# A change to a kernel

A Trainium2 kernel in Tile. Each change is traced through the code before it is run; then its result is given, and at the end why.

## The inputs

From the reference program:

~~~python
D_MODEL = 1024
BATCH = 1
SEQ = 1024
DEPTH = 2
DEC_BATCH = 8
DEC_SEQ = 1
PAST_LEN = 1024
PAGE_SIZE = 128
N_MIXERS = 2
N_A = (DEPTH + 1) // 2
N_B = DEPTH // 2
D_RNN = D_MODEL
LRU_BLOCKS = 4
LRU_BW = D_RNN // LRU_BLOCKS
LRU_C = 8.0
CONV_W = 4
N_HEADS = 16
N_KV = 4
GROUP = N_HEADS // N_KV
HEAD_DIM = 64
Q_DIM = N_HEADS * HEAD_DIM
KV_DIM = N_KV * HEAD_DIM
QKV_DIM = Q_DIM + 2 * KV_DIM
WINDOW = 128
BLOCK = WINDOW
D_FF = 4 * D_MODEL
RMS_EPS = 1e-6
NEG_INF = -1e30
kernel_name = "hybrid_rglru_swa_sink_decoder_step"
_drawn_inputs = setup_inputs
def setup_inputs(seed: int = 0) -> dict:
    key = jax.random.key(seed)
    ks = jax.random.split(key, 24)
    f32 = jnp.float32
    w_buf = min(WINDOW, PAST_LEN)
    def nrm(k, shape, scale):
        return jax.random.normal(k, shape, f32) * scale
    u = jax.random.uniform(ks[15], (N_A, D_RNN), f32, minval=0.9, maxval=0.999)
    a_base = u ** (1.0 / LRU_C)
    lam = jnp.log(a_base) - jnp.log1p(-a_base)
    return {
        "x_prompt": nrm(ks[0], (BATCH, SEQ, D_MODEL), 1.0),
        "x_sample": nrm(ks[1], (DEC_BATCH, DEC_SEQ, D_MODEL), 1.0),
        "state_rglru_h": nrm(ks[2], (N_A, DEC_BATCH, D_RNN), 0.5),
        "state_rglru_conv": nrm(ks[3], (N_A, DEC_BATCH, CONV_W - 1, D_RNN), 1.0),
        "cache_swa_k": nrm(ks[4], (N_B, DEC_BATCH, w_buf, N_KV, HEAD_DIM), 1.0),
        "cache_swa_v": nrm(ks[5], (N_B, DEC_BATCH, w_buf, N_KV, HEAD_DIM), 1.0),
        "norm_mix_g": 1.0 + nrm(ks[6], (DEPTH, D_MODEL), 0.02),
        "norm_mlp_g": 1.0 + nrm(ks[7], (DEPTH, D_MODEL), 0.02),
        "lru_w_in": nrm(ks[8], (N_A, D_MODEL, 2 * D_RNN), D_MODEL ** -0.5),
        "lru_conv_w": nrm(ks[9], (N_A, CONV_W, D_RNN), CONV_W ** -0.5),
        "lru_conv_b": nrm(ks[10], (N_A, D_RNN), 0.01),
        "lru_w_a": nrm(ks[11], (N_A, LRU_BLOCKS, LRU_BW, LRU_BW), LRU_BW ** -0.5),
        "lru_b_a": nrm(ks[12], (N_A, D_RNN), 0.01),
        "lru_w_x": nrm(ks[13], (N_A, LRU_BLOCKS, LRU_BW, LRU_BW), LRU_BW ** -0.5),
        "lru_b_x": nrm(ks[14], (N_A, D_RNN), 0.01),
        "lru_lambda": lam,
        "lru_w_out": nrm(ks[16], (N_A, D_RNN, D_MODEL), D_RNN ** -0.5),
        "attn_w_qkv": nrm(ks[17], (N_B, D_MODEL, QKV_DIM), D_MODEL ** -0.5),
        "attn_q_norm": 1.0 + nrm(ks[18], (N_B, HEAD_DIM), 0.02),
        "attn_k_norm": 1.0 + nrm(ks[19], (N_B, HEAD_DIM), 0.02),
        "attn_sinks": nrm(ks[20], (N_B, N_HEADS), 0.5),
        "attn_w_out": nrm(ks[21], (N_B, Q_DIM, D_MODEL), Q_DIM ** -0.5),
        "mlp_w_up": nrm(ks[22], (DEPTH, D_MODEL, D_FF), D_MODEL ** -0.5),
        "mlp_w_down": nrm(ks[23], (DEPTH, D_FF, D_MODEL), 0.7 * D_FF ** -0.5),
    }
def setup_inputs(seed=0):
    import zlib
    import numpy as np
    out = dict(_drawn_inputs(seed))
    spreads = {}
    factors = {'norm_mlp_g': 2.911,
     'lru_b_a': 25.613,
     'lru_b_x': 8.0,
     'attn_q_norm': 45.392,
     'attn_k_norm': 7.856,
     'attn_sinks': 200.0}
    for name, (base, spread) in spreads.items():
        noise = np.random.default_rng([zlib.crc32(name.encode()), seed]).standard_normal(out[name].shape)
        drawn = base * np.exp(spread * noise) if base else spread * noise
        out[name] = __import__('jax').numpy.asarray(drawn.astype(out[name].dtype))
    for name, factor in factors.items():
        out[name] = (out[name] * factor).astype(out[name].dtype)
    return out
~~~

## The kernel

This version passes the check below. Parts that the changes do not touch are left out, as marked.

~~~python
import math
from contextlib import ExitStack
import numpy as np
import concourse.bass as bass
import concourse.tile as tile
from concourse import mybir
from concourse._compat import with_exitstack
F32 = mybir.dt.float32
F32R = mybir.dt.float32r
AF = mybir.ActivationFunctionType
ALU = mybir.AluOpType
PSUM = bass.MemoryType.PSUM
P = 128
D = 1024
M8 = D // P
SEQ = 1024
NS = 8
T = SEQ + NS
CH = T // 3
NCH = 3
DFF = 4096
NB = SEQ // P
HALF = T // 2
NCK = 5
NSP = [14, 15]
CHUNKS = [[range(3 * c, min(3 * c + 3, 14)) for c in range(NCK)],
          [[14, 0, 1]] + [range(3 * c - 1, 3 * c + 2) for c in range(1, NCK)]]
# ... lines 28 to 33 stand in the diff
SLOPES = [2.0 ** (-8.0 * (h + 1) / 16.0) for h in range(16)]
HEAD_PERM = [((2 * (t // 4) + u) * 4 + t % 4) for t in range(8) for u in range(2)]
VEC = {}
_off = 0
for _n, _w in (
    ("g_mix0", 8), ("g_mlp0", 8), ("g_mix1", 8), ("g_mlp1", 8),
    ("cw0", 8), ("cw1", 8), ("cw2", 8), ("cw3", 8), ("cb", 8),
    ("ba", 8), ("bx", 8), ("lam", 8), ("qg", 1), ("kg", 1),
    ("sinks", 16), ("sink_row", 1), ("slope_row", 1), ("eps", 1),
):
# ... lines 44 to 46 left out
C_DIST, C_ID, C_BLK = 0, 256, 384
# ... lines 48 to 51 left out
def trunk(ctx: ExitStack, tc: tile.TileContext, I, O):
    nc = tc.nc
    pe, act, dve, pool, sp = nc.tensor, nc.scalar, nc.vector, nc.gpsimd, nc.sync
    cp = ctx.enter_context(tc.tile_pool(name="cp", bufs=1))
    ap = ctx.enter_context(tc.tile_pool(name="ap", bufs=33))
    wp = ctx.enter_context(tc.tile_pool(name="wp", bufs=12))
    rp = ctx.enter_context(tc.tile_pool(name="rp", bufs=2))
    small = {}
    open_small = ctx.enter_context(ExitStack())
    psum = {}
    open_banks = ctx.enter_context(ExitStack())
    rs = {}
    def swap_banks(name):
# ... lines 65 to 73 stand in the diff
    def nm(s):
        cnt[0] += 1
        return f"{s}{cnt[0]}"
    def A(s="a"):
# ... lines 78 to 85 stand in the diff
    def B(tag=None):
        if tag is None:
            tag = ring[turn[0] % len(ring)]
            turn[0] += 1
        return psum["pool"].tile([P, 512], F32, tag=tag, bufs=BANKS[tag], name=nm("b" + tag))
    def DB(tag):
        return psum["pool"].tile([P, 1024], F32, tag="D" + tag, bufs=2 if tag == "G" else 1, name=nm("bD"))
    def quarters(x):
        return x.rearrange("p (b c) -> p b c", b=2)
    def inner(d):
        return quarters(d)[:, :, 0:QT]
# ... lines 97 to 103 stand in the diff
    vec = cp.tile([P, NVEC], F32, name="vec")
    aux = cp.tile([P, CH], F32, name="aux")
    act.dma_start(vec, I["vec"])
    ident = con[:, C_ID:C_ID + P]
    blk = con[:, C_BLK:C_BLK + P]
    distM = con[:, C_DIST:C_DIST + 256]
    def V(n, m=0):
        o, _ = VEC[n]
        return vec[:, o + m:o + m + 1]
    def VV(n):
        o, w = VEC[n]
        return vec[:, o:o + w]
    eps = V("eps")
    raws = []
    def fetch(n):
        while len(raws) < min(n, len(units)):
            name, j, src, _ = units[len(raws)]
            direct = name[:2] != "dn" or j < 2
            if not direct and small["kind"] != "q":
                break
            if not direct:
                raws.append(small["pool"].tile([P, RQ], F32, tag="Q", name=nm("raw")))
            elif name[:2] == "ds" and j >= 2:
                raws.append(A("raw"))
            else:
                raws.append(rp.tile([P, D], F32, tag="R", name=nm("raw")))
            with ExitStack() as s:
                if name[:2] == "ds":
                    s.enter_context(tc.issue_after(last[("ds" if j else "dn") + name[2:]]))
                if name in ("k", "q") and j == 0:
                    s.enter_context(tc.issue_after(last["ds0"]))
                ins = sp.dma_start(raws[-1][:, 0:src.shape[1]], src).ins
                if j == 34 or name[:2] == "ds":
                    last[name] = ins
    def split_unit(raw, alloc, eng, parts=1):
        hi, lo = alloc("wh"), alloc("wl")
        for q in range(parts):
            sl = slice(q * D // parts, (q + 1) * D // parts)
            act.copy(r_(hi[:, sl]), raw[:, sl])
            eng.tensor_tensor(r_(lo[:, sl]), raw[:, sl], hi[:, sl], ALU.subtract)
        return hi, lo
# ... lines 145 to 156 left out
    for layer in range(2):
        add_units(f"up{layer}", I["w_up"][layer], 2 * NPAIR, lambda j: None)
        for b in range(4 * NCK):
            for j in range(2):
                units.append((f"dn{layer}", 2 * b + j, I[f"w_dn{layer}"][2 * b + j][:, 0:2 * P * len(CHUNKS[layer][b // 4])], None))
        add_units(f"ds{layer}", I[f"w_dn{layer}"][8 * NCK:], 2 * (NPAIR - NSP[layer]), lambda j: W)
        if layer == 0:
# ... lines 164 to 167 left out
    index = {(n, j): k for k, (n, j, _, _) in enumerate(units)}
    nloaded = [0]
    def ensure(k):
        while nloaded[0] <= min(k, len(units) - 1):
            n, j, _, alloc = units[nloaded[0]]
            fetch(nloaded[0] + (4 if n[:2] == "dn" else 2))
# ... lines 174 to 178 left out
    def unit(n, j, ahead=2):
        k = index[(n, j)]
        for _ in range(ahead):
            if k + 1 < len(units) and units[k + 1][3] is not None:
                k += 1
        ensure(k)
        return loaded.pop((n, j))
# ... lines 186 to 188 left out
    def mm_steps(outs, w, xs, chunks, col=lambda k: k * P, ks=None):
        nk = len(xs)
        for k in ks or range(nk):
            for a, (wt, xt) in enumerate(passes(w if isinstance(w, tuple) else w[k], xs[k])):
                for o, c in zip(outs, chunks):
                    last["mm"] = pe.matmul(o, lhsT=r_(wt[:, col(k):col(k) + P]), rhs=r_(xt[:, cs(c)]),
                                           start=(k == 0 and a == 0), stop=(k == nk - 1 and a == 2)).ins
            yield
    def run(steps):
        for _ in steps:
            pass
    def mm_group(*args, **kw):
        run(mm_steps(*args, **kw))
    def banks3(tag=None):
        return [B(tag)[:, :CH] for _ in range(NCH)]
    def proj(w, xs, **kw):
        for c in range(NCH):
            o = B()[:, :CH]
# ... lines 207 to 217 stand in the diff
        eng.tensor_tensor(r_(lo[:, sl]), src, hi[:, sl], ALU.subtract)
    def block_sums(ps, s, w):
        hi, lo = S("shi"), S("slo")
        act.copy(r_(hi), s)
        dve.tensor_tensor(r_(lo), s, hi, ALU.subtract)
        pe.matmul(ps, lhsT=r_(w), rhs=r_(hi), start=True, stop=False)
        pe.matmul(ps, lhsT=r_(w), rhs=r_(lo), start=False, stop=True)
    class SumSq:
        def __init__(self, eng=dve):
            self.eng = eng
            self.last = None
            self.parts = []
        def add(self, x, m):
            s = S("sq")
            sq = act.activation(s, x, AF.Square).ins
            if m in (0, M8 - 1) or (m == M8 // 2 and self.eng is not dve):
                self.parts.append(s)
            else:
                eng = self.eng if m < M8 // 2 else dve
                self.last = eng.tensor_tensor(self.parts[-1], self.parts[-1], s, ALU.add).ins
            return sq, self.last
        def total(self, ps):
            s = self.parts[0]
            for x in self.parts[1:]:
                dve.tensor_tensor(s, s, x, ALU.add)
            block_sums(ps, s, ones)
    def rstd_m2(ps, out=None):
        r0, q = S("r0"), S("q")
        act.activation(q, ps, AF.Ln, bias=eps)
        act.activation(r0, q, AF.Exp, scale=-0.5)
        last["rstd"] = act.activation(q, r0, AF.Square).ins
        dve.scalar_tensor_tensor(q, ps, eps, q, ALU.add, ALU.mult)
        out = r0 if out is None else out
        dve.scalar_tensor_tensor(out, q, -3.0, r0, ALU.add, ALU.mult)
        return out
    def token_factors(ssq, out=None):
        ps = B("N")[:, :CH]
        with tc.high_priority():
            ssq.total(ps)
            return rstd_m2(ps, out)
    def norm_chunk(ssq, xs, gname, hs, c, engs=(dve, dve)):
        r = token_factors(ssq)
        for m in range(M8):
            t = S("t")
            dve.scalar_tensor_tensor(t, xs[m][:, cs(c)], V(gname, m), r, ALU.mult, ALU.mult)
            split_act_dve(hs[m][0], hs[m][1], t, cs(c), engs[m % 2])
    def pin_tables():
        tc.keep_in_program_order(act.preload_act_table_set("natural_log_exp_and_others"))
    def down_steps(w, srcs, xs, gname, hs, before=None, after=None, col=lambda m, k: k * P, early=0):
        for c in range(NCH):
            ssq = SumSq() if gname else None
            held = []
            if c == 0 and early:
                held = banks3("P")
                for m in range(3):
                    before(m, -1)
                    yield from mm_steps([held[m]], w(m), srcs, [c], col=lambda k: col(m, k), ks=range(early))
            for m in range(M8):
                if before:
                    before(m, c)
                o, ks = (held[m], range(early, M8)) if m < len(held) else (B("P" if held and m == 3 else None)[:, :CH], None)
                yield from mm_steps([o], w(m), srcs, [c], col=lambda k: col(m, k), ks=ks)
                dve.tensor_tensor(xs[m][:, cs(c)], o, xs[m][:, cs(c)], ALU.add)
                if after:
                    after(m, c)
                if gname:
                    with tc.high_priority():
                        ssq.add(xs[m][:, cs(c)], m)
            if gname:
                norm_chunk(ssq, xs, gname, hs, c)
    def entry_steps(w, srcs, xs, gname, r, spill, before, after, early=0):
        stats = []
        for c in range(NCH):
            ssq = SumSq()
            held = []
            if c == 0 and early:
                held = banks3("P")
                for m in range(3):
                    before(m, -1)
                    yield from mm_steps([held[m]], w(m), srcs, [c], ks=range(early))
            for m in range(M8):
                if m == 4 and stats:
                    factors(stats.pop(), B("N"))
                before(m, c)
                o, ks = (held[m], range(early, M8)) if m < len(held) else (B("P" if held and m == 3 else None)[:, :CH], None)
                yield from mm_steps([o], w(m), srcs, [c], ks=ks)
                x, y = xs[m][:, cs(c)], S("y")
                dve.tensor_tensor(y, o, x, ALU.add)
                act.dma_start(spill[m][:, cs(c)], y)
                ssq.add(y, m)
                act.activation(x, y, AF.Copy, scale=V(gname, m))
                if c == NCH - 1:
                    after(m)
            stats.append((ssq, r[:, cs(c)]))
        rs["late"] = stats.pop()
    def factors(stat, ps):
        ssq, out = stat
        ssq.total(ps[:, :CH])
        rstd_m2(ps[:, :CH], out)
    def out_proj(name, srcs, xsrc, gname, r, spill, **kw):
        xs, ws = [], []
        def need(n):
            while len(ws) < n:
                m = len(ws)
                ws.append(unit(name, m, 0))
                xs.append(A("x"))
                sp.dma_start(xs[m], xsrc[m])
        rs["tok"] = xs
        return xs, need, entry_steps(lambda m: ws[m], srcs, xs, gname, r, spill, **kw)
    H0, H1 = slice(0, HALF), slice(HALF, T)
    def op_of(src, alloc, n):
        t = alloc("op")
        act.copy(r_(t[:, 0:n]), src)
        dve.tensor_tensor(r_(t[:, n:2 * n]), src, t[:, 0:n], ALU.subtract)
        return t[:, 0:n], t[:, n:2 * n]
    def op_at(hi, lo):
        act.copy(r_(hi), lo)
        dve.tensor_tensor(r_(lo), lo, hi, ALU.subtract)
        return hi, lo
    class TokenOps:
        def __init__(self, xs):
            self.pairs = [(xs[2 * j], xs[2 * j + 1]) for j in range(4)]
# ... lines 340 to 343 left out
        def early(self, m):
# ... lines 345 to 350 left out
            if m % 2 == 0:
                dve.tensor_tensor(e[:, H0], e[:, H1], e[:, H0], ALU.subtract)
            else:
                dve.tensor_tensor(e[:, H1], o[:, H1], e[:, H1], ALU.subtract)
# ... lines 355 to 362 left out
        def T2(self, e, o, j):
            dve.tensor_tensor(e[:, H1], o[:, H1], e[:, H0], ALU.subtract)
# ... lines 365 to 367 left out
        def T4(self, e, o, j):
            dve.tensor_tensor(o[:, H0], o[:, H0], e[:, H1], ALU.subtract)
# ... lines 370 to 383 left out
    class PairWeights:
# ... lines 385 to 422 left out
        def take(self, n):
            kind, q, i = PROG[n]
            k = (kind, q), BY[i][0]
            self.build(self.builds.index(k) + 1)
            return self.ops.pop(k)
# ... lines 428 to 434 left out
    def product(d, first, w, xs):
        n = len(xs)
        for j, (xh, xl) in enumerate(xs):
            for a, (wt, xt) in enumerate(((w[0], xh), (w[0], xl), (w[1], xh))):
                for b in range(2):
                    ins = pe.matmul(d[:, 512 * b:512 * b + QT], lhsT=r_(wt[:, j * P:j * P + P]),
                                    rhs=r_(xt[:, QT * b:QT * b + QT]),
# ... lines 442 to 452 left out
    PLACE = {n: slice(k * HALF, (k + 1) * HALF) for k, n in enumerate(("B11", "T3", "B21", "B22", "T1", "T2", "T4"))}
    class Ahead:
        def __init__(self, layer):
            self.sums = hsum[layer]
            self.chunks = CHUNKS[layer]
            self.left = {c: [(BY[i][1], p) for i in ORDER for p in ks if p != KEPT[layer]] for c, ks in enumerate(self.chunks)}
# ... lines 459 to 461 left out
        def fetch(self, c, upto, step):
            done = self.count[c] - len(self.left[c])
            for _ in range(max(0, min(upto - done, len(self.left[c])))):
                name, p = self.left[c].pop(0)
                self.raw.append((step, c, name, load(self.sums[p][:, PLACE[name]], HALF)))
        def split(self, step):
            with tc.issue_after(last["copy"]):
                while self.raw and self.raw[0][0] <= step - 4:
                    _, c, name, t = self.raw.pop(0)
                    self.ops[c][name].append(op_at(*t))
    def sums_of(e, o, to):
        t = small["pool"].tile([P, T], F32, tag="U", name=nm("ts"))
# ... lines 474 to 476 left out
        yield
        dve.tensor_tensor(t[:, H0], e[:, H1], e[:, H0], ALU.subtract)
        dve.tensor_tensor(e[:, H1], o[:, H1], e[:, H1], ALU.subtract)
        dve.tensor_tensor(t[:, H1], o[:, H1], t[:, H0], ALU.subtract)
        yield
        put(0, e)
        put(4, t)
        dve.tensor_tensor(o[:, H0], o[:, H0], t[:, H1], ALU.subtract)
        yield
        put(6, o[:, H0])
    def sums_kept(e, o, ops):
        t = small["pool"].tile([P, T], F32, tag="U", name=nm("ts"))
        def put(name, src):
            ops[name].append(op_of(src, A, HALF))
        dve.tensor_tensor(t[:, H0], e[:, H1], e[:, H0], ALU.subtract)
        dve.tensor_tensor(t[:, H1], o[:, H1], t[:, H0], ALU.subtract)
        yield
        put("T2", t[:, H1])
        yield
        put("T1", t[:, H0])
        put("B21", o[:, H0])
        dve.tensor_tensor(o[:, H0], o[:, H0], t[:, H1], ALU.subtract)
        yield
        put("B11", e[:, H0])
        dve.tensor_tensor(e[:, H1], o[:, H1], e[:, H1], ALU.subtract)
        put("T3", e[:, H1])
        yield
# ... lines 504 to 506 left out
    def mlp_products(layer, tok, pw, r, spill, acc, gnext, after):
        ahead = Ahead(layer)
        nsp, rest = NSP[layer], 2 * (NPAIR - NSP[layer])
        hs, raw = [], []
        xs = xd
        xs[:] = [None] * M8
        st, stores = {}, []
        def last_tile(k):
            lo, hi = A("hdl"), A("hdh")
            pool.dma_start(lo, hid[layer][k])
            return hi, lo
        for n, (kind, q, i) in enumerate(PROG):
# ... lines 519 to 522 left out
            if n == 6:
                factors(rs.pop("late"), DB("Y"))
                swap_small(f"u{layer}", 3)
            if (kind, q, i) == ("up", nsp, 5 if nsp < NPAIR - 1 else 7):
                swap_small(f"q{layer}", 4)
                if nsp == NPAIR - 1:
                    fetch(len(raws) + 2)
            wt = pw.take(n)
            first = up and q < 2
            final = (kind, q) in LASTS
            if i == 1:
                st[q] = {2: DB("X" if first and q == 1 else "Y"), "g": DB("G"), "e": A("he"), "o": A("ho")}
            z = st[q]
# ... lines 536 to 539 left out
            with ExitStack() as s:
                if final and i != 1:
                    s.enter_context(tc.issue_after(last["product"]))
                last["product"] = product(d, alone, wt, (tok if up else ahead).ops[x] if up else ahead.ops[q // 4][x])
# ... lines 544 to 549 left out
            if i == 2:
                dve.tensor_tensor(e0, inner(d), e0, ALU.add)
            elif i == 5:
                dve.tensor_tensor(o1, inner(z[7]), o1, ALU.add)
            if i == (3 if final else 5) and 3 in z:
                dve.tensor_tensor(e1, g, e1, ALU.add)
            elif i == 4:
                dve.tensor_tensor(o0, inner(d), o0, ALU.add)
            ready = {4: "o", 3: "" if alone and not final else "e", 5: "e" if 3 in z else ""}.get(i, "")
            if ready and up:
                t = z[ready]
                dve.scalar_tensor_tensor(t, t, 0.0, r, ALU.min, ALU.mult)
                act.activation(t, t, AF.Square)
                if q >= nsp:
                    act.dma_start(hid[layer][2 * (q - nsp) + (ready == "o")], t)
            elif ready:
                m, t = 2 * (q % 4) + (ready == "o"), z[ready]
                if q < 4 * NCK - 4:
                    pool.dma_start(acc[m], t, accum_op=ALU.add)
                else:
                    pool.dma_start(t, acc[m], accum_op=ALU.add)
                    xs[m] = t
            if i == (4 if 3 in z else 3):
                if up and q == KEPT[layer]:
                    stores.append(sums_kept(e, o, ahead.ops[0]))
                elif up and q < nsp:
                    stores.append(sums_of(e, o, hsum[layer][q]))
                del st[q]
# ... lines 578 to 580 left out
            if up and q == NPAIR - 1:
                k = ORDER.index(i)
                ahead.fetch(0, (3 if KEPT[layer] is None else 2) * (k + 1), n)
                ahead.split(n)
            elif not up:
                c, k = q // 4, 7 * (q % 4) + ORDER.index(i)
                ahead.split(n)
                if c + 1 < NCK:
                    ahead.fetch(c + 1, 8 * k // 20 if k <= 20 else 8 + 3 * (k - 20), n)
                else:
                    if k < rest:
                        raw.append(last_tile(k))
                    if k in (11, 15, 19, 23) and raw:
# ... lines 594 to 600 stand in the diff
        return hn
    def attention(hs):
        qg = cp.tile([P, 1], F32, name="qg")
# ... lines 604 to 610 stand in the diff
        qrow = aux[:, 0:P]
        qblk = qrow.rearrange("p (n t u i) -> p n t u i", n=NS, t=2, u=2)
# ... lines 613 to 618 stand in the diff
            act.copy(x, o)
            return s, x
        def qk_norm(sx, gcol):
            s, x = sx
            st = B("N")[:, :CH]
            pe.matmul(st, lhsT=blk, rhs=s, start=True, stop=True)
            r = rstd_m2(st)
            dve.scalar_tensor_tensor(x, x, gcol, r, ALU.mult, ALU.mult)
            return x
        kst = {}
        qs = {}
        lower, upper = slice(0, P // 2), slice(P // 2, P)
        def parts(x):
            hi = S("hi")
# ... lines 633 to 652 stand in the diff
            k = qk_norm(sx, kg[:, 0:1])
            if c == 2:
                o = 2 * CH
                kout = S("kout")
                pool.tensor_copy(kout[:, :P], k[:, SEQ - P - o:SEQ - o])
                sp.dma_start(O["k"][p], kout[:, :P])
                pool.tensor_copy(ks[:, p, :], k[:, SEQ - o:T - o])
            for n, x in enumerate(parts(k)):
                for u, own in enumerate((lower, upper)):
# ... lines 662 to 676 stand in the diff
                yield
            done.add(tag)
        v_tiles = [(W("vh"), W("vl")) for _ in range(2)]
        vnew = tc.dram_tile([2, D], F32, name="vnew")
        def vblk(b, p):
            h = b // 4
            o = (b % 4) * 256 + p * P
            return [x[:, o:o + P] for x in v_tiles[h]]
        def v_proj():
            w = [unit("v", 0, 1), unit("v", 1, 1)]
            def mms(o, sl):
                n = 0
                for k in range(M8):
                    wh, wl = w[k // 4]
                    xh, xl = hs[k]
                    ws = slice((k % 4) * 256, (k % 4) * 256 + 256)
                    for xt, wt in ((xh, wh), (xh, wl), (xl, wh)):
                        pe.matmul(o, lhsT=r_(xt[:, sl]), rhs=r_(wt[:, ws]), start=(n == 0), stop=(n == 3 * M8 - 1))
                        n += 1
            for b2 in range(NB // 2):
                ps = B("S")
                for j in range(2):
                    b = 2 * b2 + j
                    mms(ps[:, j * 256:j * 256 + 256], slice(b * P, b * P + P))
                hi, lo = v_tiles[b2 // 2]
                d = slice((b2 % 2) * 512, (b2 % 2) * 512 + 512)
                act.copy(r_(hi[:, d]), ps)
                dve.tensor_tensor(r_(lo[:, d]), ps, hi[:, d], ALU.subtract)
                if b2 == 3:
                    vo = S("vo")
                    act.copy(vo[:, :256], ps[:, 256:512])
                    sp.dma_start(O["v"], vo[:, :256])
            ps = B("T")
            mms(ps[:NS, :256], slice(SEQ, T))
            vo = S("vo")
            act.copy(vo[:NS, :256], ps[:NS, :256])
            sp.dma_start(vnew.rearrange("h (n j) -> (h n) j", n=4), vo[:NS, :256])
        bias2 = A("bias")
        ses = [W("se"), W("se")]
        ses = [x[:, h * 514:h * 514 + 514].rearrange("p (u k) -> p u k", u=2) for x in ses for h in range(2)]
        outs = {}
        ohl = {}
        STEPS = [(t, b) for t in range(6) for b in range(NB)]
        STEPS += [(t, b) for t, lo, up in ((6, 0, 4), (7, 0, 4), (6, 4, 8), (7, 4, 8)) for b in range(lo, up)]
        J7 = STEPS.index((7, 3)) + 2
        osm = aux[:, 2 * P:2 * P + 8 * NS].rearrange("p (t n) -> p t n", t=8)
        live = {}
# ... lines 724 to 752 stand in the diff
            for u in range(2):
                e = se[:, u, 256 - n:256]
                pool.tensor_scalar(e, e, dn[:, 2 + u:3 + u], 0.0, ALU.mult, ALU.add)
        def stage_b(j):
            b = STEPS[j][1]
            se, pt = ses[j % 4], B("T")
            first = 1 if b == 0 else 0
            for h in range(first, 2):
                for u in range(2):
                    pe.transpose(pt[:, h * 256 + u * P:h * 256 + u * P + P], se[:, u, h * P:h * P + P], ident)
            pw = W("pt")
            hi, lo = pw[:, 0:512], pw[:, 512:1024]
            d = slice(256 * first, 512)
            act.copy(r_(hi[:, d]), pt[:, d])
            dve.tensor_tensor(r_(lo[:, d]), pt[:, d], hi[:, d], ALU.subtract)
            live["pt", j] = (hi, lo)
        def stage_c(j):
# ... lines 770 to 773 left out
            if b % 2 == 0:
                live["o"] = B("O")
            op = live["o"]
            hi, lo = live.pop(("pt", j))
# ... lines 778 to 780 left out
            for h in range(first, 2):
                vh, vl = vblk(b - 1 + h, p)
                d = slice(h * 256, h * 256 + 256)
                for x, y in ((vh, hi), (vh, lo), (vl, hi)):
                    pe.matmul(o, lhsT=r_(x), rhs=r_(y[:, d]), start=(n == 0), stop=(n == 3 * (2 - first) - 1))
                    n += 1
            if b % 2 == 1:
                dst = slice((b - 1) * P, (b + 1) * P)
                for u in range(2):
                    h = slice(64 * u, 64 * u + 64)
# ... lines 791 to 794 left out
                    else:
                        last["o"] = act.copy(r_(d[0]), src).ins
                        dve.tensor_tensor(r_(d[1]), src, d[0], ALU.subtract)
        kc, vc, zs = [], [], []
        def load_cache():
            z = S("z")
            sp.dma_start(z[:, 129:257], I["dist_s"])
            zs.append(z)
            for p in range(2):
                kt = A("kc")
                kv = kt[:, :D].rearrange("p (n j) -> p n j", n=NS)
                sp.dma_start(kv[:, :, 0:127], I["k_cache"][p])
                dve.tensor_copy(kv[:, :, 127], ks[:, p, :])
                sp.dma_start(O["ks"][p], kt[:, :D])
                kc.append(kv)
            for h in range(2):
                vt = A("vc")
                vv = vt[:, :D].rearrange("p (n j) -> p n j", n=4)
                for part in (slice(0, 112), slice(112, 127)):
                    sp.dma_start(vv[part], I["v_cache"][part, 4 * h:4 * h + 4, :])
                sp.dma_start(vt[127:128, :D], vnew[h:h + 1, :])
# ... lines 816 to 822 stand in the diff
                    pe.matmul(st[:, o:o + 8], lhsT=kc[p][:, n, :], rhs=qblk[:, n, p, :, :].rearrange("p u i -> p (u i)"),
                              start=True, stop=True)
                    yield
            sb = S("ssb")
            dve.tensor_copy(sb[:, :P], st[:, :P])
# ... lines 828 to 837 stand in the diff
            dve.reciprocal(dd[:, 1:2], dd[:, 1:2])
            dve.tensor_scalar(e[:, 0:P], e[:, 0:P], dd[:, 1:2], None, ALU.mult)
            st3 = B("N")
            pe.transpose(st3[:, :P], e[:, :P], ident)
            dve.tensor_copy(sb[:, P:2 * P], st3[:, :P])
            yield from range(8)
            st4 = B("N")
            for n in range(NS):
                for p in range(2):
                    o = n * 16 + p * 8
                    pe.matmul(st4[:, o:o + 8], lhsT=vc[n // 4][:, n % 4, p * P:p * P + P], rhs=sb[:, P + o:P + o + 8],
                              start=True, stop=True)
                    yield
            dve.tensor_copy(sb[:, :P], st4[:, :P])
            sv = sb[:, :P].rearrange("p (n q u i) -> p n q u i", n=NS, q=2, u=2)
            for t in range(8):
                p, i = divmod(t, 4)
                for u in range(2):
                    h = slice(64 * u, 64 * u + 64)
# ... lines 857 to 869 stand in the diff
            split_act_dve(ohl[t][0], ohl[t][1], outs[t][:, sl], sl)
        def between(m, c):
            if c < 0 or (m, c) == (3, 0):
                need(m + 1)
            if m >= 4 and c == 0:
                need(min(m + 2, M8))
            if (m, c) == (6, 0):
                load_cache()
            if (m, c) == (1, 1):
                side.append(samples())
            if (m, c) == (0, 2):
                for t in range(8):
                    split_act_dve(ohl[t][0], ohl[t][1], osm[:, t, :], slice(SEQ, T))
        side = []
        fill = filler()
        def take(n):
            for _ in range(n):
                next(fill, None)
        NJ = 8 * NB
        AHEAD, T0, T1, TF, J0, TA, TB, EK = 2, 24, 7, 4.35, 50, 3, 4, 6
        take(T0)
        for j in range(AHEAD):
            stage_a(j)
            take(T1)
        took = 0
        for j in range(NJ):
            if j + AHEAD < NJ:
                while ("q", STEPS[j + AHEAD][0]) not in done:
                    take(1)
# ... lines 899 to 902 left out
            take(n // 2)
            stage_b(j)
            take(n - n // 2)
# ... lines 906 to 911 left out
            if J0 <= j < J0 + 6:
                split_o(j - J0, cs(0))
            if J0 <= j < J0 + 8 and (j - J0) % 2:
                ensure(index["wo1", (j - J0) // 2])
            if j == J0 + 5:
# ... lines 917 to 919 left out
                xs, need, fill = out_proj("wo1", srcs, spill, "g_mlp1", r1, spill1, before=between, after=ahead(1), early=EK)
        take(32 - took)
        stage_c(NJ - 1)
        for t in range(6):
            with tc.issue_after(last["o"]):
                split_o(t, slice(CH, SEQ))
# ... lines 926 to 928 left out
        return xs
    warm, wo = S("warm"), B("N")
# ... lines 931 to 933 left out
    xs = [A("x") for _ in range(M8)]
# ... lines 935 to 941 left out
    def put_x(eng, ms, c):
        for m in ms:
            queue(eng, eng.dma_start, xs[m][:, cs(c)], I["xT"][m][:, cs(c)])
    def put_w(q):
        queue(sp, sp.dma_start, raws[q // 2][:, 512 * (q % 2):512 * (q % 2) + 512], I["w_first"][q])
    put_x(act, (1, 2, 3), 0)
    put_x(sp, (0,), 0)
    put_w(0)
    put_w(1)
    put_x(sp, (4, 5), 0)
    put_w(2)
    put_x(sp, (6, 7), 0)
    put_w(3)
    with tc.issue_after(order[sp]):
        fetch(4)
    for c in (1, 2):
        put_x(sp, range(M8), c)
    order.pop(act)
    pin_tables()
    act.copy(r_(ones), ones)
    hs = [(A("hh"), A("hl")) for _ in range(M8)]
    gw = 4 * M8
    dve.tensor_scalar(vec[:, :gw], vec[:, :gw], -0.5, None, ALU.mult)
    sp8 = cp.tile([P, M8], F32, name="sp8")
    nsp8 = cp.tile([P, M8], F32, name="nsp8")
    soft = S("soft")
    lam, with_e, with_z = VV("lam"), soft[:, 0:M8], soft[:, M8:2 * M8]
    act.activation(with_e, lam, AF.Abs)
    act.activation(with_e, with_e, AF.Exp, scale=-1.0)
    pool.tensor_scalar(with_z, with_e, 1.0, 2.0, ALU.mult, ALU.add)
    dve.reciprocal(with_z, with_z)
    pool.tensor_tensor(with_z, with_z, with_e, ALU.mult)
    pool.tensor_tensor(with_e, with_z, with_z, ALU.mult)
    pool.tensor_scalar(sp8, with_e, 1.0 / 19.0, 1.0 / 17.0, ALU.mult, ALU.add)
    for k in range(7, -1, -1):
        pool.tensor_tensor(sp8, sp8, with_e, ALU.mult)
        pool.tensor_scalar(sp8, sp8, 1.0, 1.0 / (2 * k + 1), ALU.mult, ALU.add)
    pool.tensor_tensor(sp8, sp8, with_z, ALU.mult)
    pool.tensor_scalar(sp8, sp8, 16.0, 0.0, ALU.mult, ALU.add)
    pool.tensor_scalar(with_e, lam, -8.0, 0.0, ALU.mult, ALU.max)
    pool.tensor_tensor(sp8, sp8, with_e, ALU.add)
    pool.tensor_scalar(nsp8, sp8, -1.0, 0.0, ALU.mult, ALU.add)
    rx = A("rt")
    def tokens(c, ms):
        for m in ms:
            x, (hi, lo), g = xs[m][:, cs(c)], hs[m], V("g_mix0", m)
            queue(act, act.activation, r_(hi[:, cs(c)]), x, AF.Copy, scale=g)
            queue(dve, dve.scalar_tensor_tensor, r_(lo[:, cs(c)]), x, g, hi[:, cs(c)], ALU.mult, ALU.subtract)
    def squares(c):
        ssq = SumSq()
        with tc.issue_after(order[act]), tc.issue_after(order[dve]):
            for m in range(M8):
                sq, add = ssq.add(xs[m][:, cs(c)], m)
                order[act], order[dve] = sq, add or order[dve]
        return ssq
    def factor(ssq, c):
        with tc.issue_after(last["mm"]):
            token_factors(ssq, rx[:, cs(c)])
    queue(sp, sp.dma_start, con, I["con"])
    cst = cp.tile([P, M8, 3, NS], F32, name="cst")
    pre = aux[:, 2 * P:2 * P + M8 * NS].rearrange("p (m n) -> p m n", m=M8)
    tap = S("tap")[:, :M8 * NS].rearrange("p (m n) -> p m n", m=M8)
    queue(sp, sp.dma_start, cst, I["conv_state"])
    h0 = cp.tile([P, M8, NS], F32, name="h0")
    queue(sp, sp.dma_start, h0, I["h_state"])
    sp.dma_start(O["conv"][:, :, 3:19].rearrange("p m (k n) -> p m k n", k=2), cst[:, :, 1:3, :])
    for k in range(3):
        wk = VV(f"cw{k}").unsqueeze(2).broadcast_to([P, M8, NS])
        pool.tensor_tensor(tap if k else pre, cst[:, :, k, :], wk, ALU.mult)
        if k:
            pool.tensor_tensor(pre, pre, tap, ALU.add)
# ... lines 1013 to 1023 left out
    def conv(m):
# ... lines 1025 to 1031 left out
        hi, lo = A("xch"), A("xcl")
# ... lines 1033 to 1038 left out
    def xr_first():
        wf = [tuple(W("w") for _ in range(2)) for _ in range(2)]
        first = [wf[k // 4] for k in range(M8)]
        at = [lambda k, u=u: k // 2 % 2 * 512 + u * 256 + k % 2 * P for u in range(2)]
        ws = [first, first]
        nloaded[0] = 2
        pair = [B()[:, :CH] for _ in range(2)]
        for q in range(4):
            tokens(0, (2 * q,))
            sl = slice(512 * (q % 2), 512 * (q % 2) + 512)
            hi, lo = wf[q // 2]
# ... lines 1050 to 1126 left out
    def gate_out(m):
# ... lines 1128 to 1133 left out
        hi, lo = A("goh"), A("gol")
# ... lines 1135 to 1156 left out
    xs, need, steps = out_proj("wo0", gl, I["xT"], "g_mlp0", r0, spill0, before=lambda m, c: need(m + 1), after=ahead(0))
# ... lines 1158 to 1160 left out
    hs = mlp(0, r0, spill0, "g_mix1", keep)
# ... lines 1162 to 1201 left out
def _layout(a):
# ... lines 1203 to 1222 left out
    cols = lambda v: v.reshape(M8, P).T
# ... lines 1224 to 1233 left out
    put("qg", np.tile(f("attn_q_norm")[0], 2)[:, None])
# ... lines 1235 to 1237 left out
    heads = np.array([(2 * p + u) * 4 + i for n in range(NS) for p in range(2) for u in range(2) for i in range(4)])
# ... lines 1239 to 1249 left out
def _build(arrays):
    import concourse.bacc as bacc
    nc = bacc.Bacc("TRN2", target_bir_lowering=False, num_devices=1)
    I = {n: nc.dram_tensor(n, a.shape, mybir.dt.from_np(a.dtype), kind="ExternalInput").ap() for n, a in arrays.items()}
# ... lines 1254 to 1277 left out
~~~

## The check

Each version is built for the chip and then run in the instruction-level simulator with its race detector on. The run must end, and the outputs must be finite and agree with the reference within bounds. A version can fail by a data race, a semaphore race, a deadlock, NaN or inf, wrong values, a read of memory that it has not written, or a refusal by the build. The simulator fills memory that was never written with NaN and refuses most reads of bytes that still belong to an earlier tile. Tile gives a tile its slot at its first write; tiles of one tag take their slots in the order in which the code first writes them, while other ready work may be reordered; a deadlock over slots is found when the kernel is built.

## Change 1, to the kernel above

~~~diff
--- before.py
+++ after.py
@@ -28,6 +28,8 @@
 KEPT = [None, 14]
 RQ = 2 * P * 3
 QT = T // 4
+KCOLS = [slice(c * CH, (c + 1) * CH) for c in range(NCH)]
+QCOLS = [slice(0, 3 * P), slice(3 * P, 6 * P), slice(6 * P, T)]
 NPAIR = DFF // (2 * P)
 EPS = 1e-6
 MASKED = 256.0 * 1e30
@@ -65,9 +67,10 @@
         open_banks.close()
         psum["pool"] = open_banks.enter_context(tc.tile_pool(name=name, bufs=8, space=PSUM, reuse_waits="tile"))
     swap_banks("p0")
-    def swap_small(name, bufs):
+    def swap_small(name, bufs, width=CH):
         open_small.close()
         small["kind"] = name[0]
+        small["width"] = width
         small["pool"] = open_small.enter_context(tc.tile_pool(name=name, bufs=bufs, reuse_waits="tile"))
     swap_small("s0", 9)
     cnt = [0]
@@ -78,8 +81,9 @@
         return ap.tile([P, T], F32, tag="A", name=nm(s))
     def W(s="w"):
         return wp.tile([P, T], F32, tag="W", name=nm(s))
-    def S(s="s"):
-        return small["pool"].tile([P, CH], F32, tag="S", name=nm(s))
+    def S(s="s", n=CH):
+        t = small["pool"].tile([P, small["width"]], F32, tag="S", name=nm(s))
+        return t if n == small["width"] else t[:, :n]
     BANKS = {"N": 1, "P": 3, "S": 2, "T": 1, "O": 1}
     ring = ["P", "P", "P", "S", "S", "T", "O"]
     turn = [0]
@@ -97,7 +101,7 @@
     def r_(x):
         return x.bitcast(F32R)
     def cs(c):
-        return slice(c * CH, (c + 1) * CH)
+        return c if isinstance(c, slice) else slice(c * CH, (c + 1) * CH)
     con = cp.tile([P, NCONST], F32, name="con")
     ones = cp.tile([P, P], F32, name="ones")
     pool.memset(ones, 1.0 / D)
@@ -207,11 +211,12 @@
             mm_group([o], w, xs, [c], **kw)
             yield c, o
     last = {}
-    def proj_many(ws, xs, evac):
+    def proj_many(ws, xs, evac, cols):
         for c in range(NCH):
             for i, w in enumerate(ws):
-                o = B()[:, :CH]
-                mm_group([o], w, xs, [c])
+                sl = cols[i][c]
+                o = B()[:, :sl.stop - sl.start]
+                mm_group([o], w, xs, [sl])
                 evac(i, c, o)
     def split_act_dve(hi, lo, src, sl, eng=dve):
         act.copy(r_(hi[:, sl]), src)
@@ -594,7 +599,7 @@
                         with tc.issue_after(last["copy"]):
                             hs.append(op_at(*raw.pop(0)))
         swap_banks(f"pd{layer}")
-        swap_small(f"s{layer + 1}", 9)
+        swap_small(f"s{layer + 1}", *((9,) if layer else (8, QCOLS[0].stop)))
         ws = [unit(f"ds{layer}", j, min(2, rest - 1 - j)) for j in range(rest)]
         hn = [(A("hh"), A("hl")) for _ in range(M8)] if gnext else None
         run(down_steps(lambda m: ws, hs, xs, gnext, hn, after=after, col=lambda m, k: m * P))
@@ -604,7 +609,7 @@
         kg = cp.tile([P, 1], F32, name="kg")
         nsink = cp.tile([P, 16], F32, name="nsink")
         nsink_row = cp.tile([P, 1], F32, name="nsink_row")
-        dve.tensor_scalar(qg, V("qg"), -0.0625, None, ALU.mult)
+        dve.tensor_scalar(qg, V("qg"), 0.0625, None, ALU.mult)
         dve.tensor_scalar(kg, V("kg"), -0.5, None, ALU.mult)
         dve.tensor_scalar(nsink, VV("sinks"), -1.0, None, ALU.mult)
         dve.tensor_scalar(nsink_row, V("sink_row"), -1.0, None, ALU.mult)
@@ -613,6 +618,8 @@
         pool.memset(qrow, 0.0)
         ks = aux[:, P:P + 2 * NS].rearrange("p (t n) -> p t n", t=2)
         den = [cp.tile([P, 4], F32, name=f"den{i}") for i in range(4)]
+        fac = [cp.tile([P, 6 * NB], F32, name=f"fac{i}") for i in range(3)]
+        halves = blk[:, 0:P:P // 2]
         def take_out(o):
             s, x = S("sq"), S("x")
             act.activation(s, o, AF.Square)
@@ -633,20 +640,42 @@
             act.copy(r_(hi), x)
             dve.tensor_tensor(r_(x), x, hi, ALU.subtract)
             return hi, x
-        def q_evac(t, c, sx):
+        def factors_of(y, x, st, q):
+            act.activation(q, st, AF.Ln, bias=eps)
+            act.activation(y, q, AF.Exp, scale=-0.5)
+            act.activation(q, y, AF.Square)
+            dve.scalar_tensor_tensor(q, st, eps, q, ALU.add, ALU.mult)
+            dve.scalar_tensor_tensor(y, q, -3.0, y, ALU.add, ALU.mult)
+            dve.scalar_tensor_tensor(x, st, eps, y, ALU.add, ALU.mult)
+        def q_take(t, c, ps):
             p, i = divmod(t, 4)
+            sl = QCOLS[c]
+            n = sl.stop - sl.start
             if c == 0:
                 qs[t] = (A("q0"), A("q1"))
-            q = qk_norm(sx, qg[:, 0:1])
+            s, hi, lo = S("sq", n), S("hi", n), S("lo", n)
+            act.activation(s, ps, AF.Square)
+            act.activation(r_(hi), ps, AF.Identity, scale=qg[:, 0:1])
+            dve.scalar_tensor_tensor(r_(lo), ps, qg[:, 0:1], hi, ALU.mult, ALU.subtract)
             if c == 2:
-                o = 2 * CH
                 for u in range(2):
                     h = slice(64 * u, 64 * u + 64)
-                    pool.tensor_copy(qblk[h, :, p, u, i], q[h, SEQ - o:T - o])
-            hi, lo = parts(q)
+                    dve.tensor_copy(qblk[h, :, p, u, i], ps[h, SEQ - sl.start:T - sl.start])
             for u, (own, other) in enumerate(((lower, upper), (upper, lower))):
-                sp.dma_start(qs[t][u][own, cs(c)], hi[own, :])
-                sp.dma_start(qs[t][u][other, cs(c)], lo[own, :])
+                sp.dma_start(qs[t][u][own, sl], hi[own, :])
+                sp.dma_start(qs[t][u][other, sl], lo[own, :])
+            return s
+        stq = {}
+        def q_stats(t, c, s):
+            if c == 0:
+                stq[t] = B("N")[:, :2 * NB]
+            for b in range(3 * c, min(3 * c + 3, NB)):
+                pe.matmul(stq[t][:, 2 * b:2 * b + 2], lhsT=s[:, (b - 3 * c) * P:(b - 3 * c) * P + P], rhs=halves, start=True, stop=True)
+            if c == 2:
+                factors_of(*(fac[t % 3][:, 2 * NB * k:2 * NB * k + 2 * NB] if k < 2 else stq.pop(t) if k == 2 else
+                             fac[t % 3][:, 4 * NB:6 * NB] for k in range(4)))
+        def q_evac(t, c, ps):
+            q_stats(t, c, q_take(t, c, ps))
         def k_evac(p, c, sx):
             if c == 0:
                 kst[p] = [(A("kh"), A("kl")) for _ in range(2)]
@@ -662,15 +691,15 @@
                     for half in (lower, upper):
                         sp.dma_start(kst[p][u][n][half, cs(c)], x[own, :])
         done = {("q", 0), ("k", 0)}
-        def proj_steps(tag, w, evac):
-            ps = banks3("P")
+        def proj_steps(tag, w, cols, take, evac):
+            ps = [B("P")[:, :sl.stop - sl.start] for sl in cols]
             for k in range(M8):
                 for a, (wt, xt) in enumerate(passes(w, hs[k])):
-                    for c in range(NCH):
-                        pe.matmul(ps[c], lhsT=r_(wt[:, k * P:k * P + P]), rhs=r_(xt[:, cs(c)]),
+                    for c, sl in enumerate(cols):
+                        pe.matmul(ps[c], lhsT=r_(wt[:, k * P:k * P + P]), rhs=r_(xt[:, sl]),
                                   start=(k == 0 and a == 0), stop=(k == M8 - 1 and a == 2))
                     yield
-            sx = [take_out(o) for o in ps]
+            sx = [take(c, o) for c, o in enumerate(ps)]
             yield
             for c in range(NCH):
                 evac(c, sx[c])
@@ -724,29 +753,28 @@
         def heads(t):
             p, i = divmod(t, 4)
             return [(2 * p + u) * 4 + i for u in range(2)]
-        def bias_of(t):
-            for u, hd in enumerate(heads(t)):
-                o = (t % 2) * 512 + u * 256
-                pool.tensor_scalar(bias2[:, o:o + 256], distM, -SLOPES[hd], 0.0, ALU.mult, ALU.add)
         def stage_a(j):
             t, b = STEPS[j]
             p, i = divmod(t, 4)
-            if b == 0:
-                bias_of(t)
             se, dn, s = ses[j % 4], den[j % 4], B("S")
             hd = heads(t)
-            pool.tensor_copy(se[:, :, 256], nsink[:, hd[0]:hd[1] + 1:4])
             k0 = max(b - 1, 0) * P
             n = P if b == 0 else 2 * P
+            f = fac[t % 3]
+            for u in range(2):
+                o = (j % 2) * 512 + u * 256
+                pool.tensor_scalar(bias2[:, o + 256 - n:o + 256], distM[:, 256 - n:256], f[:, 2 * NB + 2 * b + u:2 * NB + 2 * b + u + 1],
+                                   0.25 * SLOPES[hd[u]], ALU.mult, ALU.mult)
+            pool.tensor_copy(se[:, :, 256], nsink[:, hd[0]:hd[1] + 1:4])
             for u in range(2):
                 for a, y in enumerate(kst[p][u]):
                     pe.matmul(s[:, u * 256:u * 256 + 256], lhsT=r_(qs[t][u][:, b * P:b * P + P]), rhs=r_(y[:, k0:k0 + 256]),
                               start=(a == 0), stop=(a == 1))
             for u in range(2):
-                o = (t % 2) * 512 + u * 256 + 256
+                o = (j % 2) * 512 + u * 256 + 256
                 dve.tensor_tensor_reduce(
                     se[:, u, 256 - n:256], s[:, u * 256:u * 256 + n], bias2[:, o - n:o],
-                    scale=-1.0, scalar=nsink[:, hd[u]:hd[u] + 1], op0=ALU.add, op1=ALU.min, accum_out=dn[:, u:u + 1])
+                    scale=f[:, 2 * b + u:2 * b + u + 1], scalar=nsink[:, hd[u]:hd[u] + 1], op0=ALU.add, op1=ALU.min, accum_out=dn[:, u:u + 1])
                 act.activation(se[:, u, 256 - n:257], se[:, u, 256 - n:257], AF.Exp, scale=-1.0,
                                bias=dn[:, u:u + 1], accum_out=dn[:, 2 + u:3 + u])
             dve.reciprocal(dn[:, 2:4], dn[:, 2:4])
@@ -816,7 +844,16 @@
                 sp.dma_start(O["vs"][h], vt[:, :D])
                 vc.append(vv)
         def samples():
+            sq, qn = S("sq"), S("qn")
+            dve.tensor_tensor(sq[:, :P], qrow, qrow, ALU.mult)
+            dve.tensor_scalar(qn[:, :P], qrow, qg[:, 0:1], None, ALU.mult)
+            qblk = qn[:, :P].rearrange("p (n t u i) -> p n t u i", n=NS, t=2, u=2)
+            dd = cp.tile([P, 5], F32, name="dd")
             st = B("N")
+            for u in range(2):
+                pe.matmul(st[:, P:P + 1], lhsT=sq[:, :P], rhs=halves[:, u:u + 1], start=u == 0, stop=u == 1)
+            factors_of(dd[:, 2:3], dd[:, 3:4], st[:, P:P + 1], dd[:, 4:5])
+            dve.tensor_scalar(dd[:, 3:4], dd[:, 3:4], -0.25, None, ALU.mult)
             for n in range(NS):
                 for p in range(2):
                     o = n * 16 + p * 8
@@ -828,10 +865,9 @@
             st2 = B("N")
             pe.transpose(st2[:, :P], sb[:, :P], ident)
             z = zs[0]
-            dve.tensor_scalar(z[:, 129:257], z[:, 129:257], V("slope_row"), None, ALU.mult)
+            dve.tensor_scalar(z[:, 129:257], z[:, 129:257], V("slope_row"), dd[:, 3:4], ALU.mult, ALU.mult)
             dve.tensor_copy(z[:, 128:129], nsink_row)
-            dd = cp.tile([P, 2], F32, name="dd")
-            dve.tensor_tensor_reduce(z[:, 0:P], st2[:, :P], z[:, 129:257], scale=-1.0, scalar=nsink_row[:, 0:1],
+            dve.tensor_tensor_reduce(z[:, 0:P], st2[:, :P], z[:, 129:257], scale=dd[:, 2:3], scalar=nsink_row[:, 0:1],
                                      op0=ALU.add, op1=ALU.min, accum_out=dd[:, 0:1])
             e = S("e")
             act.activation(e[:, 0:P + 1], z[:, 0:P + 1], AF.Exp, scale=-1.0, bias=dd[:, 0:1], accum_out=dd[:, 1:2])
@@ -857,13 +893,14 @@
                     dve.tensor_copy(osm[h, t, :], sv[h, :, p, u, i])
         with tc.issue_after(last["copy"]):
             wk, wq = unit("k", 0, 1), unit("q", 0, 1)
-        proj_many([wk, wq], hs, lambda i, c, o: (q_evac if i else k_evac)(0, c, take_out(o)))
+        proj_many([wk, wq], hs, lambda i, c, o: q_evac(0, c, o) if i else k_evac(0, c, take_out(o)), (KCOLS, QCOLS))
         v_proj()
         def filler():
             for t in range(1, 8):
                 if t == 4:
-                    yield from proj_steps(("k", 1), unit("k", 1, 1), lambda *a: k_evac(1, *a))
-                yield from proj_steps(("q", t), unit("q", t, 1 if t < 7 else 0), lambda *a, t=t: q_evac(t, *a))
+                    yield from proj_steps(("k", 1), unit("k", 1, 1), KCOLS, lambda c, o: take_out(o), lambda *a: k_evac(1, *a))
+                yield from proj_steps(("q", t), unit("q", t, 1 if t < 7 else 0), QCOLS, lambda *a, t=t: q_take(t, *a),
+                                      lambda *a, t=t: q_stats(t, *a))
         def split_o(t, sl):
             if t not in ohl:
                 ohl[t] = (A("oh"), A("ol"))
~~~

### Trace

1. Hunks in order.
- `KCOLS` has widths 344, 344, 344. `QCOLS` is 0:384, 384:768, 768:1032.
- `swap_small` takes a width, and `S` takes `n` and slices.
- `cs` passes slices through. `proj_many` takes columns per weight, with banks from the `B()` ring.
- Pool `s1` becomes 8 slots of 384 floats.
- `qg` changes sign.
- New `fac[0..2]` of [128, 48] in `cp`, and `halves`, columns 0 and 64 of `blk`.
- `factors_of`, `q_take`, `q_stats` are new. `stq[t]` takes tag "N" at c=0 and is read at c=2.
- `proj_steps` takes `cols` and `take`, on tag "P".
- `bias_of` is removed. `bias2` is written per step at `(j % 2) * 512`, and `scale` becomes an AP.
- `samples` gains `sq`, `qn`, a five-column `dd` and column 128 of its "N" bank.
- The calls to `proj_many` and `proj_steps` pass the new arguments.

2. SBUF space, bytes per partition.
- `ap` 33×4128 = 136224, `wp` 12×4128 = 49536, `rp` 2×4096 = 8192.
- The largest small pool stays 12384 (`s0` 9×1376, `u` 3×4128). `s1` falls to 8×1536 = 12288.
- Printed `cp` tiles, at 32-byte padding and with `con` taken as 512 columns: 2048+512+480+1376+64+768+256+64+64+32+128+32 = 5824.
- Before: 212160. `fac` adds 576, giving 212736 against about 212,800.
- `NCONST` and any further `cp` tiles are in lines left out. The printed total fits with under 100 bytes to spare.

3. Do the signs agree?
- `rstd_m2` yields −2r, so the old q was x·(−0.0625g)(−2r) = 0.125·g·r·x. The old `se` was −s + slope·dist.
- The new product s' uses 0.0625·g·x. `factors_of` gives y = −2r and x = (st+eps)·y = −2/r.
- y·s' = −s, and y·dist·x·0.25·slope = slope·dist, because y·x = 4. The expression equals the old one.
- The argument generator passes `fac[:, 0:16]`, `fac[:, 16:32]`, `stq`, `fac[:, 32:48]`. `stage_a` reads `2*b+u` and `16+2*b+u`, which are those columns.

4. `q_stats` shapes. c=0 covers b=0..2, c=1 covers b=3..5, c=2 covers b=6,7. The last `lhsT` columns are 128:256 of a 264-wide `s`. All 16 columns of `stq` are written before `factors_of`. Each matmul has `start=True, stop=True`. The Trainium skill, PSUM — Partial Sum Buffer, states that such a matmul clears bits over the bank and leaves the data, so earlier columns survive.

5. `q_take` operands. The `qblk` copy reads `ps[h, 256:264]`, inside width 264. It moved from `pool` to `dve`, which can read PSUM. `scalar_tensor_tensor` has one PSUM tensor input. The unnormalised q lands in `qrow`, whose other half stays zero from `pool.memset`.

6. How long is tag "N" held in `proj_many`? `BANKS["N"]` is 1, and `B` passes `bufs=BANKS[tag]`. The loop runs `c` outside and `[wk, wq]` inside, so the code order is:
- c=0, k: `qk_norm` writes `st = B("N")`, `rstd_m2` reads it, and the slot is freed.
- c=0, q: `stq[0] = B("N")`, first written for b=0. Its last readers are in `factors_of` at c=2.
- c=1, k: `take_out` writes "S" tiles `sq` and `x`. `qk_norm` asks for a new "N" tile. `rstd_m2` makes the "S" tiles `r0` and `q`, and `q` is first written by `act.activation(q, ps, AF.Ln, bias=eps)` from that new `st`.
- c=1, q: `q_take` writes `S("sq", n)`, and `q_stats` reads it into `stq[0][:, 6:12]`.

7. Can the scheduler run the q work ahead of the blocked k work?
- `st` of k, c=1 gets the only "N" slot once `stq[0]` is released.
- That release needs the `q_stats(0, 1)` and `q_stats(0, 2)` matmuls, which read the `sq` tiles of `q_take`.
- Those tiles carry tag "S". Tiles of one tag are first written in code order, so `sq` of q, c=1 comes after `q` and `r0` of k, c=1.
- That `q` tile is first written from `st` of k, c=1.
- The chain closes on itself: `st`(k,1) → release of `stq[0]` → `sq`(q,1) → `q`(k,1) → `st`(k,1).
In the old code every "N" tile of `proj_many` was read out inside the `qk_norm` call that made it, so no such overlap arose. This cycle over slots holds on every schedule.

8. The same tag inside `filler`. For t=1..7, `evac(c, sx[c])` runs three times with yields between. The printed parts of `stage_a`, `stage_b` and `stage_c` take "S", "T" and "O" banks only. The k=1 projection finishes its three `k_evac` calls before q=4 begins. `stq[t]` meets no competitor there.

9. "S" slots in `proj_steps`. Three `q_take` calls make 9 tiles against 8 slots. `hi` and `lo` of c=0 are released by their `sp.dma_start` copies, which need only the "A" tiles `qs[t]`. The ninth tile gets a slot without waiting for `q_stats`.

10. Reuse of `fac[t % 3]`. Each projection has about 28 yields, and 38 are taken before j=0. At TF = 4.35 a step, q=3 overwrites `fac[0]` near j=10, while the last `stage_a` of t=0 is traced at j=5. q=7 overwrites `fac[1]` near j=43, and t=4 ends at j=37. The lines that set `n` are left out. On the printed constants the overwrite comes after the last reader.

11. `bias2`. For b=0 the write covers `o+128:o+256`, and the read `bias2[:, o - n:o]`, with `o` raised by 256, covers the same columns. For b≥1 both cover 256 columns. The highest column is 1024 of 1032. Writer and reader share one `stage_a` call, and Tile orders the reuse two steps later. The removed `bias_of` carried no explicit wait.

12. `samples`.
- Column 128 of `st` accumulates both halves with `start=u == 0`. One half is zero per row, so the sum is the mean square of the row's own head.
- `dd[:, 3]` becomes 0.5/r, and y·0.5/r = −1 reproduces the old `scale=-1.0` on the bias.
- The local `qblk` is bound before its use, and `dd[:, 2:5]` is written before it is read.

13. New operand forms. `tensor_tensor_reduce` now takes `scale` and `scalar` both as fp32 [P,1] operands. The Trainium skill, VectorE: DVE Perf Modes, allows two such scalars of one dtype. Whether this builder takes an AP for `scale`, or a one-column fp32 matmul, the Trainium skill does not say. Both stay open.

14. Weighing. The arithmetic, bounds and first reads close. The thin SBUF margin and the AP `scale` are possible refusals that rest on lines left out or on the builder. The cycle of step 7 follows from printed lines alone: one "N" slot, held by `stq[0]` across the interleaved `qk_norm` of k. The build is expected to report a deadlock over slots in `proj_many` at c=1.

Verdict before the run: it deadlocks (chance of passing: 12 in 100).

### Result

The version deadlocked.

~~~text
DeadlockException: Deadlock detected!
Tile bN1338_11510 (needed by I-11511, InstMatmult from kernel.py::631) is waiting for a slot of tag 'N' of pool 'pd0' (bufs=1); all of that tag's slots are held by bN1334_11477.
Tile bP1374_11921 (needed by I-11924, InstMatmult from kernel.py::699) is waiting for a slot of tag 'P' of pool 'pd0' (bufs=3); all of that tag's slots are held by bP1342_11531, bP1346_11569, bP1354_11623.
Tile bS1396_12078 (needed by I-12082, InstMatmult from kernel.py::771) is waiting for a slot of tag 'S' of pool 'pd0' (bufs=2); all of that tag's slots are held by bS1367_11833, bS1377_11996.
Tile raw1467_12647 (needed by I-12648, InstDMACopy from kernel.py::139) is waiting for a slot of tag 'R' of pool 'rp' (bufs=2); all of that tag's slots are held by raw1390_12060, raw1425_12330.
If the tiles on a line above must be live at the same time, raise bufs= for their tag or give some of them another tag.
  line 1298, in kernel: nc = _build(arrays)
  line 1292, in _build: with tile.TileContext(nc) as tc:
~~~

## Trying a fix

Step 7 found it: bN1338_11510 is the `st` of `k` at c=1 in `proj_many`, and bN1334_11477 is `stq[0]`. Running each weight's three column ranges together closes every `qk_norm` bank before `stq[0]` opens. The other three lines of the message lie behind that block.

~~~diff
--- before.py
+++ after.py
@@ -213,6 +213,6 @@
     last = {}
     def proj_many(ws, xs, evac, cols):
-        for c in range(NCH):
-            for i, w in enumerate(ws):
+        for i, w in enumerate(ws):
+            for c in range(NCH):
                 sl = cols[i][c]
                 o = B()[:, :sl.stop - sl.start]
~~~

All three "N" tiles of `k` are now read out before `stq[0]` is first written, and no other "N" tile comes before `factors_of` reads it. Both weights are already loaded, and the number of tiles and the ring's tag sequence stay the same. The remaining risk is a fault hidden behind the deadlock: the 8 small slots beside `samples`, the reuse of `fac`, or the new scale operand. Chance of passing: 72 in 100.

The patched version passed the check.

The pass confirms that the cycle in `proj_many` stopped the build and that the waits on "P", "S" and "R" lay behind it; the patched version was not run on a chip. The patch cures the fault for the check and keeps the whole change. It gives up the alternation of `k` and `q` within each c. Holding back the `q_stats` calls until k's last `qk_norm` would be another place, untested.

## Why change 1 failed

The deciding rule is the check's own statement that tiles of one tag are first written in the order in which the code writes them. It puts the "S" tiles that the release of `stq[0]` needs behind "S" tiles that need the waiting `st`. `qk_norm` and `"N": 1` also stand in the passing kernel, where `rstd_m2` read each such tile out within the same call.

On a chip. The build stops while the instructions are being ordered, so no program exists and nothing reaches a chip.

The trace in hindsight. Step 7 decided it, built on step 6. Step 2 rested on left-out lines for `NCONST` and further `cp` tiles. Step 8 rested on left-out parts of `stage_c`, and step 10 on left-out parts of the step loop, so its figures j=10 and j=43 were estimates. The patched version keeps the same `fac` tiles, pool sizes, AP `scale` and one-column matmul, which settles the doubts of steps 2 and 13 for the build. It also keeps `stq[t]` held across c in `filler` and nine "S" tiles on 8 slots, so the conclusions of steps 8 to 10 hold in the simulator; on the chip, not run. The trace named no second fault, and the run showed none.

To carry over. When a change keeps a tile live across several trips of a loop, list every other allocation of its tag traced between its first write and its last read. Where the tiles that must be live together with it outnumber the tag's slots, check whether the release that the next tile waits for depends on that waiting tile, directly or through the first-write order of another tag.
